# A change to a kernel

A Trainium2 kernel in raw Bass. Each change is traced through the code before it is run; then its result is given, and at the end why.

## The inputs

From the reference program:

~~~python
D_MODEL = 1024
BATCH = 1
SEQ = 2048
DEPTH = 1
N_MIXERS = 4
BLOCK = 128
EPS = 1e-6
SB_HEADS = 16
SB_HEAD_DIM = D_MODEL // SB_HEADS
SB_WIDTH = SB_HEADS * SB_HEAD_DIM
GM_WIDTH = 2 * D_MODEL
GM_CHUNK = 128
GM_GROUPS = 16
CV_WIDTH = 2 * D_MODEL
CV_KERNEL = 31
FX_HEADS = 16
FX_HEAD_DIM = D_MODEL // FX_HEADS
FX_WIDTH = FX_HEADS * FX_HEAD_DIM
kernel_name = "hybrid_sb_gmlp_conv_fox_trunk"
_drawn_inputs = setup_inputs
def setup_inputs(seed: int = 0) -> dict:
    key = jax.random.key(seed)
    ks = iter(jax.random.split(key, 32))
    nA, nB, nC, nD = _layer_counts()
    f32 = jnp.float32
    def nrm(shape, scale):
        return jax.random.normal(next(ks), shape, f32) * scale
    def gain(n, width):
        return 1.0 + nrm((n, width), 0.02)
    d_in = D_MODEL ** -0.5
    return {
        "x": nrm((BATCH, SEQ, D_MODEL), 1.0),
        "a_norm": gain(nA, D_MODEL),
        "a_w_in": nrm((nA, D_MODEL, 4 * SB_WIDTH), d_in),
        "a_w_out": nrm((nA, SB_WIDTH, D_MODEL), SB_WIDTH ** -0.5),
        "b_norm": gain(nB, D_MODEL),
        "b_w_in": nrm((nB, D_MODEL, 3 * GM_WIDTH), d_in),
        "b_v_ln_g": gain(nB, GM_WIDTH),
        "b_v_ln_b": nrm((nB, GM_WIDTH), 0.02),
        "b_w_s": nrm((nB, GM_GROUPS, GM_CHUNK, GM_CHUNK), GM_CHUNK ** -0.5),
        "b_b_s": 1.0 + nrm((nB, GM_GROUPS, GM_CHUNK), 0.1),
        "b_w_out": nrm((nB, GM_WIDTH, D_MODEL), GM_WIDTH ** -0.5),
        "c_norm": gain(nC, D_MODEL),
        "c_w_in": nrm((nC, D_MODEL, 3 * CV_WIDTH), d_in),
        "c_conv_w": nrm((nC, CV_KERNEL, CV_WIDTH), CV_KERNEL ** -0.5),
        "c_conv_b": nrm((nC, CV_WIDTH), 0.02),
        "c_ln_g": gain(nC, CV_WIDTH),
        "c_ln_b": nrm((nC, CV_WIDTH), 0.02),
        "c_w_out": nrm((nC, CV_WIDTH, D_MODEL), CV_WIDTH ** -0.5),
        "d_norm": gain(nD, D_MODEL),
        "d_w_in": nrm((nD, D_MODEL, 4 * FX_WIDTH + FX_HEADS), d_in),
        "d_b_f": 3.0 + nrm((nD, FX_HEADS), 0.5),
        "d_w_out": nrm((nD, FX_WIDTH, D_MODEL), FX_WIDTH ** -0.5),
        "final_norm": 1.0 + nrm((D_MODEL,), 0.02),
    }
def setup_inputs(seed=0):
    import zlib
    import numpy as np
    out = dict(_drawn_inputs(seed))
    spreads = {}
    factors = {'a_norm': 4.658, 'final_norm': 2.825}
    for name, (base, spread) in spreads.items():
        noise = np.random.default_rng([zlib.crc32(name.encode()), seed]).standard_normal(out[name].shape)
        drawn = base * np.exp(spread * noise) if base else spread * noise
        out[name] = __import__('jax').numpy.asarray(drawn.astype(out[name].dtype))
    for name, factor in factors.items():
        out[name] = (out[name] * factor).astype(out[name].dtype)
    return out
~~~

## The kernel

This version passes the check below. Parts that the changes do not touch are left out, as marked.

~~~python
import concourse.bass as bass
from concourse import mybir
from contextlib import ExitStack
F32 = mybir.dt.float32
F32R = mybir.dt.float32r
BF16 = mybir.dt.bfloat16
ALU = mybir.AluOpType
ACT = mybir.ActivationFunctionType
P = 128
S = 2048
D = 1024
H = 16
DH = D // H
KT = D // P
NB = S // P
CH = 512
NC = S // CH
CB = CH // P
EPS = 1e-6
Z_SCALE = DH ** -0.5
HD = D // 2
HH = H // 2
GB = 2
GT = GB * P
SCRATCH = 1024
KB = 1024
AT_IDENT = SCRATCH + 128
AT_HT_HI = AT_IDENT + 512
AT_HT_LO = AT_HT_HI + 64 * KB
BASE = AT_HT_LO + 64 * KB
AT_W = [(BASE + 8 * KB * b, BASE + 8 * KB * b + 4 * KB) for b in range(2)]
AT_Y = BASE + 16 * KB
AT_X = BASE + 24 * KB
AT_U = BASE + 32 * KB
AT_RT = BASE + 56 * KB
AT_DV = BASE + 68 * KB
AT_OST = BASE + 80 * KB
AT_A = BASE + 84 * KB
AT_B = BASE + 86 * KB
AT_MASK = BASE + 88 * KB
AT_VT = BASE + 90 * KB
AT_SMALL = AT_VT + 512
AT_WV = [(BASE, BASE + 16 * KB), (BASE + 32 * KB, BASE + 48 * KB)]
AT_XT = [BASE + 64 * KB, BASE + 68 * KB, BASE + 72 * KB]
AT_XROW = [BASE + 76 * KB, BASE + 84 * KB]
AT_VST = AT_OST
AT_JUNK = BASE + 92 * KB
AT_VFIRST = AT_U + 16 * KB
AT_PAIR = BASE + 76 * KB
AT_WSTAGE = [(BASE + a * KB, BASE + b * KB) for a, b in ((16, 24), (20, 28), (84, 76))]
RW = len(AT_WSTAGE)
AT_WO_HI = AT_HT_HI
AT_WO_LO = AT_HT_LO
AT_SLOT = [(AT_HT_HI + 32 * KB, AT_HT_HI + 40 * KB, AT_HT_LO + 32 * KB),
           (AT_HT_HI + 48 * KB, AT_HT_HI + 56 * KB, AT_HT_LO + 48 * KB)]
AT_SLOT += [(BASE + at * KB, BASE + (at + 8) * KB, BASE + (at + 16) * KB) for at in (0, 24, 48)]
AT_XAGAIN = [AT_HT_LO + 40 * KB, AT_HT_LO + 44 * KB, BASE + 72 * KB, BASE + 76 * KB]
AT_NORM_ROW = AT_HT_LO + 56 * KB
AT_JUNK2 = AT_HT_LO + 60 * KB
AT_STAT2 = AT_HT_LO + 62 * KB
def place(nc, name, shape, dt, offset):
    return nc.alloc_sbuf_tensor_at(name, shape, dt, offset=offset)
def as_f32(ap):
    return ap.bitcast(F32)
QPM = 3 * KT
LAST_G = KT - 2
def column_tiles():
    tiles = []
    for i in range(KT):
        tiles += [("k", i), ("q", i)]
        if i >= 2:
            tiles.append(("g", i - 2))
    return tiles + [("g", i) for i in range(LAST_G, KT)]
def projection_groups():
    number = {tile: n for n, tile in enumerate(TILES)}
    order = []
    for i in range(KT):
        k, q = number["k", i], number["q", i]
        order += [(k, 0), (q, 0), (k, 1)] if i == 0 else [(k, 0), (k, 1), (q, 0)]
        order += [(k, 2), (k, 3), (q, 1), (q, 2), (q, 3)]
        if i >= 2:
            order += [(number["g", i - 2], c) for c in range(NC)]
    first, last = number["g", LAST_G], number["g", KT - 1]
    return order + [(first, 2), (first, 0), (last, 2), (last, 0), (first, 1), (last, 1), (first, 3), (last, 3)]
TILES = column_tiles()
GROUPS = projection_groups()
NT = len(TILES)
NG = len(GROUPS)
GROUP_OF = {(TILES[t][0], TILES[t][1], c): g for g, (t, c) in enumerate(GROUPS)}
FIRST_G = [min(g for g, (t, _) in enumerate(GROUPS) if t == n) for n in range(NT)]
FINAL_G = [max(g for g, (t, _) in enumerate(GROUPS) if t == n) for n in range(NT)]
def stores_through(g):
    return sum(16 if TILES[t][0] == "g" else 32 for t, _ in GROUPS[:g + 1])
GATES_STORED = stores_through(NG - 1)
def column_tile_index(tile):
    kind, pair = tile
    return {"q": 0, "k": KT, "g": 2 * KT}[kind] + pair
STEPS = [(h, c, j, r) for h in range(H) for c in range(NC) for j in range(c, NC) for r in range(CB)]
HS = len(STEPS) // H
NS = len(STEPS)
LEAD_SCORES = 9
LEAD_TURN = 2
LEAD_SCAN = 6
RU, RZ, RT, RO, RP = 3, 2, 3, 2, 2
TURN_AFTER = 4
BEFORE = 4
LEAD_FILL = 6
FILL_NUM, FILL_DEN = 677, 200
def filled(n):
    made = BEFORE * QPM + LEAD_FILL * min(n + 1 + LEAD_SCORES, LEAD_SCORES)
    return min(made + max(n + 1, 0) * FILL_NUM // FILL_DEN, NG * QPM)
def done_step(g):
    n = -LEAD_SCORES - 1
    while filled(n) < (g + 1) * QPM:
        n += 1
    return n
DONE = [done_step(g) for g in range(NG)]
LOAD_W = {DONE[FINAL_G[t - 2]] + 1: t for t in range(2, NT)}
HI_W = {n + 5: t for n, t in LOAD_W.items()}
LO_W = {n + 7: t for n, t in LOAD_W.items()}
GROUPS_DONE = {n: [g for g in range(BEFORE, NG) if DONE[g] == n] for n in range(-LEAD_SCORES, NS + 8)}
WO_FROM = DONE[GROUP_OF["g", KT - 1, 1]] + 1
WO_AT = {WO_FROM + k: k for k in range(KT)}
def each_head(offsets):
    return {max(HS * h + at, -LEAD_SCORES): (h, j) for h in range(H) for j, at in enumerate(offsets) if h or j > 1}
PAIR_LOAD = each_head((-17, -14, -10, -3))
PAIR_DIF = each_head((-14, -11, -7, 0))
PAIR_HI = each_head((-12, -9, -5, 2))
PAIR_LO = each_head((-10, -7, -3, 4))
TG = S // GT
OUTM = GB * 2 * QPM
RG = len(AT_SLOT)
RX = len(AT_XAGAIN)
SHORT_FROM = DONE[GROUP_OF["g", KT - 1, 2]] + 1
LAST_K_FROM = NS - HS + 4 * CB + 3
REST_FROM = DONE[NG - 1] + 1
PIECE = 2
PIECES = KT // PIECE
PIECE_STEP = [SHORT_FROM + 4, SHORT_FROM + 8, SHORT_FROM + 12, LAST_K_FROM + 4] + [REST_FROM + at for at in (6, 7, 8, 10)]
LAST_PIECE_STEP = PIECE_STEP[-1] + 4
SUM_AT = {n: i for i, n in enumerate(PIECE_STEP)}
GATE_AT = {n + 2: i for i, n in enumerate(PIECE_STEP)}
LOW_AT = {n + 4: i for i, n in enumerate(PIECE_STEP)}
OUT_FROM = REST_FROM
OUT_FILL = 6
def out_filled(n):
    return min(max(n + 1 - OUT_FROM, 0) * OUT_FILL, OUTM)
def score_cols(m):
    _, c, j, r = STEPS[m]
    return r * P if j == c else 0
def sigma_block(m):
    _, c, j, r = STEPS[m]
    return CB - 1 - r if j == c else r
def turn_width(m):
    _, c, j, _ = STEPS[m]
    return (sigma_block(m) + 1) * P if j == c else CH
def chunk_end(m):
    h, c, j, r = STEPS[m]
    return NC * h + c if j == NC - 1 and r == CB - 1 else None
def inside(m):
    return 0 <= m < NS
CHAIN = 5
def rms_chain(nc, dve, chain, count, mean_sq, root, recip, tmp):
    def link(ins):
        nonlocal count
        ins.then_inc(chain, 1)
        count = count + 1
        dve.wait_ge(chain, count)
    link(nc.vector.reciprocal(recip, root))
    link(nc.vector.tensor_tensor(tmp, recip, recip, ALU.mult))
    link(nc.vector.tensor_tensor(tmp, tmp, mean_sq, ALU.mult))
    link(nc.vector.tensor_scalar(tmp, tmp, -0.5, 1.5, ALU.mult, ALU.add))
    link(nc.vector.tensor_tensor(recip, recip, tmp, ALU.mult))
    return count
def all_stages(nc, x, xT, a_norm, w_v, w_qkg, w_out, wo_low_parts, v_dram, qk_hi, qk_lo, g_dram, o_hi, o_lo,
                         final_norm, out):
    with ExitStack() as ctx:
        def sem(name):
            return ctx.enter_context(nc.semaphore(name))
        def sems(name, count):
            return [sem(f"{name}{n}") for n in range(count)]
        ident = place(nc, "ident", [P, P], F32, AT_IDENT)
# ... lines 183 to 197 left out
        v_first = place(nc, "v_first_rows", [NB, D], F32, AT_VFIRST)
# ... lines 199 to 209 left out
        rt_lo = [place(nc, f"r_turned_lo{n}", [P, CH], F32R, AT_RT + 4 * KB * n + 2 * KB) for n in range(RT)]
        o_st = [place(nc, f"o_stage{n}", [P, CH], F32, AT_OST + 2 * KB * n) for n in range(RO)]
        unbroken = place(nc, "unbroken", [P, CH], F32, AT_MASK)
        vT = place(nc, "v_first_T", [P, KT, NB], F32, AT_VT)
        wo_hi = place(nc, "wo_hi", [P, KT, D], F32R, AT_WO_HI)
        wo_raw = place(nc, "wo_raw", [P, KT, D], F32, AT_WO_HI)
        wo_lo = place(nc, "wo_lo", [P, KT, D], F32R, AT_WO_LO)
# ... lines 217 to 219 left out
        oa = [place(nc, f"o_part_hi{n}", [P, KT, GT], F32, at[0]) for n, at in enumerate(AT_SLOT)]
        ob = [place(nc, f"o_part_lo{n}", [P, KT, GT], F32, at[1]) for n, at in enumerate(AT_SLOT)]
# ... lines 222 to 229 left out
        def pb(name):
            return ctx.enter_context(nc.psum_tensor(name, [P, CH], F32))
        z_ps = [pb(f"z_ps{n}") for n in range(RZ)]
        t_ps = [pb(f"turn_ps{n}") for n in range(RT)]
        o_ps = pb("o_ps")
# ... lines 235 to 262 left out
        s_vfirst = sem("v_first_loaded")
        s_vturned = sem("v_first_turned")
        s_vT = sem("v_first_ready")
        s_wraw = sems("w_raw_loaded", 2)
        s_whi = sem("w_hi_ready")
        s_wlo = sem("w_lo_ready")
        s_p = sem("projected")
# ... lines 270 to 273 left out
        s_const = sem("constants_ready")
# ... lines 275 to 282 left out
        s_ost = sem("o_evacuated")
# ... lines 284 to 292 left out
        s_in = sems("group_loaded", RG)
        s_first = sem("first_group_last_k_loaded")
        s_psum = sem("piece_summed")
        s_pstart = sem("piece_started")
        s_pgated = sem("piece_gated")
        s_phigh = sem("piece_hi_ready")
        s_plow = sem("piece_lo_ready")
        s_sum = sem("group_parts_added")
        s_start = sem("group_started")
        s_gated = sem("group_gated")
        s_mhi = sem("gated_hi_ready")
        s_mlo = sem("gated_lo_ready")
# ... lines 305 to 316 left out
        def block_of(s):
            return s // CB, slice((s % CB) * P, (s % CB + 1) * P)
        def piece_ks(i):
            k = i % PIECES * PIECE
            return slice(k, k + PIECE)
        def y_banks(n):
            return y_ps[max(n - 1, 0) % len(y_ps)]
        def quarter(q):
            return slice(2 * q, 2 * q + 2)
        def v_stored(eng, v):
            eng.wait_ge(s_vout[v % 2], sum(32 if n % NB else 16 for n in range(v % 2, v + 1, 2)))
        def dv_free(eng, h, j):
            if h and j < NC - 1:
                eng.wait_ge(s_dvused, (NC - 1) * (h - 1) + j + 1)
            if h and j == NC - 1:
                eng.wait_ge(s_o, NC * h)
        with nc.Block() as block:
            @block.sync
            def _(sp):
                def load_x(s):
                    if s >= 2:
                        sp.wait_ge(s_sumsq, s - 1)
                    sp.dma_start(xrow[s % 2][:], x[s * P:(s + 1) * P, :]).then_inc(s_x[s % 2], 16)
                def load_xT(n):
                    if n >= 3:
                        sp.wait_ge(s_hlo, n - 2)
                    sp.dma_start(xt[n % 3][:], xT[n % NB]).then_inc(s_xT[n % 3], 16)
                def load_wv(f, q):
                    sp.dma_start(wv_raw[f][:, quarter(q), :], w_v[f, :, quarter(q), :]).then_inc(s_wvraw[f][q], 16)
                def load_pair(h, j):
                    d = NC * h + j
                    if d >= 2:
                        sp.wait_ge(s_dlo, d - 1)
                    blocks = slice(j * CB, (j + 1) * CB)
                    sp.dma_start(va[d % 2][:], v_dram[h, 0:P, blocks, :]).then_inc(s_va[d % 2], 16)
                    sp.dma_start(vb[d % 2][:], v_dram[h, 1:P + 1, blocks, :]).then_inc(s_va[d % 2], 16)
                def load_w(t):
                    if t >= 2:
                        sp.wait_ge(s_p, FINAL_G[t - 2] + 1)
                    sp.dma_start(w_raw[t % 2][:], w_qkg[column_tile_index(TILES[t])]).then_inc(s_wraw[t % 2], 16)
                def load_out_weight(k):
                    if k == 0:
                        sp.wait_ge(s_sumsq, NB)
                    if k >= RW:
                        sp.wait_ge(s_wost[k % RW], 16 * (k // RW))
                    sp.dma_start(stage_raw[k % RW][:], w_out[k * P:(k + 1) * P, :]).then_inc(s_woraw[k % RW], 16)
                def store_out_weight(k):
                    rows = slice(k * P, (k + 1) * P)
                    sp.wait_ge(s_wolo, k + 1)
                    sp.dma_start(wo_low_parts[rows, :], as_f32(stage_lo[k % RW][:])).then_inc(s_wost[k % RW], 16)
                def out_weights_stored(k):
                    for n in range(RW):
                        sp.wait_ge(s_wost[n], 16 * len(range(n, k + 1, RW)))
                def load_k(h, j):
                    sp.wait_ge(s_gst, stores_through(GROUP_OF["k", h // 2, j]))
                    if h:
                        sp.wait_ge(s_z, STEPS.index((h - 1, j, j, CB - 1)) + 1)
                    rows, cols = slice(D + h * DH, D + (h + 1) * DH), slice(j * CH, (j + 1) * CH)
                    sp.dma_start(as_f32(k_parts[0:DH, cols]), qk_hi[rows, cols]).then_inc(s_k[j], 16)
                    sp.dma_start(as_f32(k_parts[DH:P, cols]), qk_lo[rows, cols]).then_inc(s_k[j], 16)
                def load_q(h, c):
                    sp.wait_ge(s_gst, stores_through(GROUP_OF["q", h // 2, c]))
                    before = (h, c - 2) if c >= 2 else (h - 1, c + 2)
                    if before[0] >= 0:
                        sp.wait_ge(s_z, STEPS.index((*before, NC - 1, CB - 1)) + 1)
                    rows, cols = slice(h * DH, (h + 1) * DH), slice(c * CH, (c + 1) * CH)
                    for tile, top, bottom in ((q_parts, qk_hi, qk_lo), (q_swapped, qk_lo, qk_hi)):
                        sp.dma_start(as_f32(tile[c % 2][0:DH, :]), top[rows, cols]).then_inc(s_q[c % 2], 16)
                        sp.dma_start(as_f32(tile[c % 2][DH:P, :]), bottom[rows, cols]).then_inc(s_q[c % 2], 16)
                def chunk_stored(c):
                    sp.wait_ge(s_oout[c % RO], 32 * ((NC * (H - 1) + c) // RO + 1))
                def load_group(t, k, loaded):
                    rows, cols = slice(k.start * P, k.stop * P), slice(t * GT, (t + 1) * GT)
                    for tile, src in ((oa, o_hi), (ob, o_lo), (gt, g_dram)):
                        sp.dma_start(tile[t % RG][:, k, :], src[rows, cols].rearrange("(k p) t -> p k t", p=P)).then_inc(loaded, 16)
                def load_xy(b):
                    if b >= RX:
                        sp.wait_ge(s_stored[b % RX], 16 * (b // RX))
                    sp.dma_start(xy[b % RX][:], x[b * P:(b + 1) * P, :]).then_inc(s_xy[b % RX], 16)
# ... lines 396 to 440 left out
                for n in range(-LEAD_SCORES, NS):
# ... lines 442 to 486 left out
                    if n == REST_FROM:
                        sp.wait_ge(s_p, NG)
                        load_group(1, slice(0, KT), s_in[1])
                        sp.dma_start(norm_row[:], final_norm.rearrange("(a n) -> a n", a=1).to_broadcast([P, D])).then_inc(s_nrow, 16)
                    if n == NS - 2:
                        sp.wait_ge(s_z, NS)
# ... lines 493 to 495 left out
                    if n == NS - 1:
                        sp.wait_ge(s_t, NS)
                        load_group(3, slice(0, KT), s_in[3])
                sp.wait_ge(s_o, H * NC)
                load_xy(2)
                load_xy(3)
                chunk_stored(2)
                load_group(4, slice(0, KT), s_in[4])
                for t in range(RG, TG):
                    chunk_stored(t // GB)
                    sp.wait_ge(s_y, 2 * GB * (t - RG + 1))
                    load_group(t, slice(0, KT), s_in[t % RG])
                    for b in range(GB):
# ... lines 509 to 515 left out
            def _(pool):
                nc.gpsimd.memset(ident[:], 0.0).then_inc(s_ident, 1)
                pool.wait_ge(s_ident, 1)
                nc.gpsimd.affine_select(out=ident[:], in_=ident[:], compare_op=ALU.not_equal, fill=1.0, base=0,
                                        pattern=[[-1, P]], channel_multiplier=1).then_inc(s_ident, 1)
                nc.gpsimd.memset(unbroken[:], 1.0).then_inc(s_const, 1)
                pool.wait_ge(s_const, 1)
                nc.gpsimd.affine_select(out=unbroken[:], in_=unbroken[:], compare_op=ALU.is_ge, fill=0.0, base=0,
                                        pattern=[[-1, CH]], channel_multiplier=1).then_inc(s_const, 1)
                pool.wait_ge(s_norm, 16)
                for t in range(NT):
                    pool.wait_ge(s_wraw[t % 2], 16 * (t // 2 + 1))
                    for k in range(KT):
                        last = nc.gpsimd.tensor_scalar(w_raw[t % 2][:, k, :], w_raw[t % 2][:, k, :], norm_col[:, k:k + 1], None, ALU.mult)
                    last.then_inc(s_wnormed, 1)
                for t in range(2, TG):
                    pool.wait_ge(s_in[t % RG], 48 * (t // RG + 1))
                    nc.gpsimd.tensor_tensor(oa[t % RG][:], oa[t % RG][:], ob[t % RG][:], ALU.add).then_inc(s_sum, 1)
                    pool.wait_ge(s_sum, t - 1)
                    blocks = oa[t % RG][:].rearrange("p k (b t) -> p k b t", t=P)
                    start_v = vT[:, :, t * GB:(t + 1) * GB].unsqueeze(3).to_broadcast([P, KT, GB, P])
                    nc.gpsimd.tensor_tensor(blocks, blocks, start_v, ALU.add).then_inc(s_start, 1)
            @block.tensor
            def _(pe):
                def turn_scale(s):
                    c, tok = block_of(s)
                    pe.wait_ge(s_chain, CHAIN * (s + 1))
                    nc.tensor.transpose(row_ps[c][:, tok], scale[:, s:s + 1].to_broadcast([P, P]), ident[:]).then_inc(s_row, 1)
                def products(v, ks):
                    f, (c, tok) = v // NB, block_of(v % NB)
                    for k in ks:
                        for n, (a, b) in enumerate(((hT_hi, wv_hi[f]), (hT_hi, wv_lo[f]), (hT_lo, wv_hi[f]))):
                            last = nc.tensor.matmul(p_ps[v % 2][:], a[:, c, k, tok], b[:, k, :],
                                                    start=(k == 0 and n == 0), stop=(k == KT - 1 and n == 2))
                    return last
                for q in range(KT // 2):
                    pe.wait_ge(s_wvlo, q + 1)
                    for v in range(2):
# ... lines 554 to 556 left out
                        if q == KT // 2 - 1:
                            last.then_inc(s_v, 1)
                pe.wait_ge(s_ident, 2)
                for v in range(2, 2 * NB):
# ... lines 561 to 569 left out
                def project(start, stop):
                    for i in range(start, stop):
                        g, n = i // QPM, i % QPM
                        t, c = GROUPS[g]
                        if n == 0:
                            if g == FIRST_G[t]:
                                pe.wait_ge(s_wlo, t + 1)
                            if t < 2:
                                pe.wait_ge(s_hlo, NB + (c + 1) * CB)
                            if g < RP:
                                pe.wait_ge(s_vst, 2 * NB - RP + g + 1)
                            else:
                                pe.wait_ge(s_plo, g - RP + 1)
                        k, (a, b) = n // 3, ((w_hi, hT_hi), (w_hi, hT_lo), (w_lo, hT_hi))[n % 3]
                        last = nc.tensor.matmul(p_ps[g % RP][:], a[t % 2][:, k, :], b[:, c, k, :],
                                                start=(n == 0), stop=(n == QPM - 1))
                        if n == QPM - 1:
                            last.then_inc(s_p, 1)
# ... lines 588 to 601 left out
                def turn(m):
                    _, c, j, _ = STEPS[m]
                    r = sigma_block(m)
                    unit = (m // CB) % RU
                    pe.wait_ge(s_r, m - m % CB + CB)
                    for t in range(turn_width(m) // P):
                        lo = t * P if j == c else 0
                        last = nc.tensor.transpose(t_ps[m % RT][:, t * P:(t + 1) * P],
                                                   u_t[unit][t][:, r * P - lo:(r + 1) * P - lo], ident[:])
                    last.then_inc(s_t, 1)
                def weigh(m):
                    h, c, j, r = STEPS[m]
                    w = turn_width(m)
                    if c == 0 and r == 0:
                        pe.wait_ge(s_dlo, NC * h + j + 1)
                    begin, end = j == c and r == 0, j == NC - 1 and r == CB - 1
                    if begin and NC * h + c:
                        pe.wait_ge(s_ost, NC * h + c)
                    pe.wait_ge(s_lo, m + 1)
                    weights = dv_head[:, j * CB + sigma_block(m), :]
                    nc.tensor.matmul(o_ps[:, 0:w], weights, rt_hi[m % RT][:, 0:w], start=begin, stop=False)
                    last = nc.tensor.matmul(o_ps[:, 0:w], weights, rt_lo[m % RT][:, 0:w], start=False, stop=end)
                    if end:
                        last.then_inc(s_o, 1)
                    elif j == c and r == CB - 1:
                        last.then_inc(s_dvused, 1)
                def put_out(start, stop):
                    for i in range(start, stop):
# ... lines 630 to 639 left out
                        if i == OUTM:
                            pe.wait_ge(s_plow, 2 * PIECES)
                        if t >= 2 and i % OUTM == 0:
                            pe.wait_ge(s_mlo, t - 1)
# ... lines 644 to 651 left out
                        if m == QPM - 1:
                            last.then_inc(s_y, 1)
                project(0, filled(-LEAD_SCORES - 1))
                pe.wait_ge(s_vfirst, 16)
                for k in range(KT):
                    last = nc.tensor.transpose(t_ps[2][:, k * NB:(k + 1) * NB], v_first[:, k * P:(k + 1) * P], ident[0:NB, 0:NB])
                last.then_inc(s_vturned, 1)
                for n in range(-LEAD_SCORES, NS):
                    if inside(n + LEAD_SCORES):
                        scores(n + LEAD_SCORES)
                    if inside(n + LEAD_TURN):
                        if n + LEAD_TURN == RT - 1:
                            pe.wait_ge(s_vT, 1)
                        turn(n + LEAD_TURN)
                    project(filled(n - 1), filled(n))
# ... lines 667 to 669 left out
                pe.wait_ge(s_u, NS)
                pe.wait_ge(s_ost, H * NC)
                put_out(out_filled(NS - 1), TG * OUTM)
            @block.scalar
            def _(act):
                def square(s):
                    act.wait_ge(s_x[s % 2], 16 * (s // 2 + 1))
                    if s:
                        act.wait_ge(s_sumsq, s)
                    nc.scalar.activation(junk[:], xrow[s % 2][:], ACT.Square, accum_out=stat[:, s, 0:1]).then_inc(s_sumsq, 1)
                def root(s):
                    act.wait_ge(s_mean, s + 1)
                    nc.scalar.activation(stat[:, s, 2:3], stat[:, s, 1:2], ACT.Sqrt).then_inc(s_root, 1)
                def h_hi(n):
                    c, tok = block_of(n % NB)
                    if n < NB:
                        act.wait_ge(s_xT[n % 3], 16 * (n // 3 + 1))
                    else:
                        act.wait_ge(s_scaled, n - NB + 1)
                        act.wait_ge(s_v, n + 1)
                    nc.scalar.activation(hT_hi[:, c, :, tok], xt[n % 3][:], ACT.Copy).then_inc(s_hhi, 1)
                def wv_high(f, q):
                    act.wait_ge(s_wvraw[f][q], 16)
                    for k in range(2 * q, 2 * q + 2):
                        last = nc.scalar.activation(wv_hi[f][:, k, :], wv_raw[f][:, k, :], ACT.Copy, scale=norm_col[:, k:k + 1])
                    last.then_inc(s_wvhi, 1)
                def empty_v(v):
                    f, t = v // NB, v % NB
# ... lines 698 to 708 left out
                def dv_hi(h, j):
                    d = NC * h + j
                    act.wait_ge(s_dif, d + 1)
                    dv_free(act, h, j)
                    nc.scalar.activation(dv_head[:, j * CB:(j + 1) * CB, 0:DH], va[d % 2][:], ACT.Copy).then_inc(s_dhi, 1)
                def weight_hi(t):
                    act.wait_ge(s_wnormed, t + 1)
                    nc.scalar.activation(w_hi[t % 2][:], w_raw[t % 2][:], ACT.Copy).then_inc(s_whi, 1)
                def made_high(g):
                    kind = TILES[GROUPS[g][0]][0]
                    act.wait_ge(s_p, g + 1)
                    if g:
                        act.wait_ge(s_gst, stores_through(g - 1))
                    if kind == "g":
                        nc.scalar.activation(as_f32(made_hi[:]), p_ps[g % RP][:], ACT.Sigmoid).then_inc(s_phi, 1)
                    else:
                        nc.scalar.activation(made_hi[:], p_ps[g % RP][:], ACT.Copy).then_inc(s_phi, 1)
                def store_made(g):
                    t, c = GROUPS[g]
                    kind, pair = TILES[t]
                    cols = slice(c * CH, (c + 1) * CH)
                    row = pair * P + (D if kind == "k" else 0)
                    act.wait_ge(s_plo, g + 1)
                    if kind == "g":
                        act.dma_start(g_dram[row:row + P, cols], as_f32(made_lo[:])).then_inc(s_gst, 16)
                    else:
                        act.dma_start(qk_hi[row:row + P, cols], as_f32(made_hi[:])).then_inc(s_gst, 16)
                        act.dma_start(qk_lo[row:row + P, cols], as_f32(made_lo[:])).then_inc(s_gst, 16)
                def out_weight_hi(k):
                    act.wait_ge(s_woraw[k % RW], 16 * (k // RW + 1))
                    nc.scalar.activation(stage_hi[k % RW][:], stage_raw[k % RW][:], ACT.Copy).then_inc(s_wohi, 1)
                def out_weight_high(k):
                    act.wait_ge(s_woagain[k], 16)
                    nc.scalar.activation(wo_hi[:, k, :], wo_raw[:, k, :], ACT.Copy).then_inc(s_woparts, 1)
                def stick(m):
                    w = CH - score_cols(m)
                    act.wait_ge(s_z, m + 1)
                    nc.scalar.activation(u_t[(m // CB) % RU][STEPS[m][3]][:, 0:w], z_ps[m % RZ][:, 0:w],
                                         ACT.Sigmoid, scale=-Z_SCALE).then_inc(s_u, 1)
                def hi(m):
                    w = turn_width(m)
                    act.wait_ge(s_t, m + 1)
                    nc.scalar.activation(rt_hi[m % RT][:, 0:w], t_ps[m % RT][:, 0:w], ACT.Copy).then_inc(s_hi, 1)
                def empty(e):
                    act.wait_ge(s_o, e + 1)
                    if e >= RO:
                        act.wait_ge(s_oout[e % RO], 32 * (e // RO))
                    nc.scalar.activation(o_st[e % RO][:], o_ps[:], ACT.Copy).then_inc(s_ost, 1)
                def store_o(e):
                    h, c = e // NC, e % NC
                    rows, cols = slice(h * DH, (h + 1) * DH), slice(c * CH, (c + 1) * CH)
                    act.wait_ge(s_ost, e + 1)
                    act.dma_start(o_hi[rows, cols], o_st[e % RO][0:DH, :]).then_inc(s_oout[e % RO], 16)
                    act.dma_start(o_lo[rows, cols], o_st[e % RO][DH:P, :]).then_inc(s_oout[e % RO], 16)
                def piece_start(i):
                    t, k = i // PIECES, piece_ks(i)
                    act.wait_ge(s_psum, i + 1)
                    for j in range(k.start, k.stop):
                        for b in range(GB):
                            part = oa[t][:, j, b * P:(b + 1) * P]
                            first = t * GB + b
                            last = nc.scalar.activation(part, part, ACT.Identity, bias=vT[:, j, first:first + 1])
                    last.then_inc(s_pstart, 1)
                def piece_high(i):
                    t, k = i // PIECES, piece_ks(i)
                    act.wait_ge(s_pgated, i + 1)
                    nc.scalar.activation(m_hi[t][:, k, :], oa[t][:, k, :], ACT.Copy).then_inc(s_phigh, 1)
                def gated_high(t):
                    act.wait_ge(s_gated, t - 1)
                    nc.scalar.activation(m_hi[t % RG][:], oa[t % RG][:], ACT.Copy).then_inc(s_mhi, 1)
                def y_root(n):
                    act.wait_ge(s_ymean, n + 1)
                    nc.scalar.activation(stat2[:, n % RX, 2:3], stat2[:, n % RX, 1:2], ACT.Sqrt).then_inc(s_yroot, 1)
                def finish(n):
                    act.wait_ge(s_res, 2 * n + 2)
                    if n:
                        act.wait_ge(s_ysq, n)
                    nc.scalar.activation(junk2[:], xy[n % RX][:], ACT.Square, accum_out=stat2[:, n % RX, 0:1]).then_inc(s_ysq, 1)
                    y_root(n)
                    act.wait_ge(s_out, n + 1)
                    act.dma_start(out[n * P:(n + 1) * P, :], xy[n % RX][:]).then_inc(s_stored[n % RX], 16)
# ... lines 790 to 839 left out
                    made_high(g)
                    store_made(g)
                act.wait_ge(s_vturned, 1)
                nc.scalar.activation(vT[:].rearrange("p k b -> p (k b)"), t_ps[2][:, 0:KT * NB], ACT.Copy).then_inc(s_vT, 1)
                for v in range(2 * NB - 2, 2 * NB):
                    v_stored(act, v)
                for n in range(-LEAD_SCORES, LAST_PIECE_STEP + 1):
# ... lines 847 to 860 left out
                        weight_hi(HI_W[n])
                    if n in PAIR_HI:
                        dv_hi(*PAIR_HI[n])
                    if n in SUM_AT:
                        piece_start(SUM_AT[n])
                    if n in GATE_AT:
                        piece_high(GATE_AT[n])
                    if n - 4 in WO_AT:
                        out_weight_high(WO_AT[n - 4])
                for t in range(1, TG):
                    if t + 1 < TG:
                        gated_high(t + 1)
# ... lines 873 to 878 left out
            def _(dve):
                def mean(s):
                    dve.wait_ge(s_sumsq, s + 1)
                    nc.vector.tensor_scalar(stat[:, s, 1:2], stat[:, s, 0:1], 1.0 / D, EPS, ALU.mult, ALU.add).then_inc(s_mean, 1)
                def chain(s):
                    dve.wait_ge(s_root, s + 1)
                    rms_chain(nc, dve, s_chain, CHAIN * s, stat[:, s, 1:2], stat[:, s, 2:3], scale[:, s:s + 1], stat[:, s, 3:4])
                def scaled(s):
                    n = NB + s
                    c, tok = block_of(s)
                    dve.wait_ge(s_xT[n % 3], 16 * (n // 3 + 1))
                    dve.wait_ge(s_row, s + 1)
                    row = row_ps[c][:, tok].unsqueeze(1).to_broadcast([P, KT, P])
                    nc.vector.tensor_tensor(xt[n % 3][:], xt[n % 3][:], row, ALU.mult).then_inc(s_scaled, 1)
                def h_lo(n):
                    c, tok = block_of(n % NB)
                    dve.wait_ge(s_hhi, n + 1)
                    nc.vector.tensor_tensor(hT_lo[:, c, :, tok], xt[n % 3][:], as_f32(hT_hi[:, c, :, tok]),
                                            ALU.subtract).then_inc(s_hlo, 1)
                def wv_low(f, q):
                    dve.wait_ge(s_wvhi, 4 * f + q + 1)
                    for k in range(2 * q, 2 * q + 2):
                        last = nc.vector.scalar_tensor_tensor(wv_lo[f][:, k, :], wv_raw[f][:, k, :], norm_col[:, k:k + 1],
                                                              as_f32(wv_hi[f][:, k, :]), ALU.mult, ALU.subtract)
                    last.then_inc(s_wvlo, 1)
                def dif(h, j):
                    d = NC * h + j
                    dve.wait_ge(s_va[d % 2], 32 * (d // 2 + 1))
                    nc.vector.tensor_tensor(va[d % 2][:], vb[d % 2][:], va[d % 2][:], ALU.subtract).then_inc(s_dif, 1)
                def dv_low(h, j):
                    d = NC * h + j
                    dve.wait_ge(s_dhi, d + 1)
                    blocks = slice(j * CB, (j + 1) * CB)
                    nc.vector.tensor_tensor(dv_head[:, blocks, DH:P], va[d % 2][:], as_f32(dv_head[:, blocks, 0:DH]),
                                            ALU.subtract).then_inc(s_dlo, 1)
                def out_weight_lo(k):
                    dve.wait_ge(s_wohi, k + 1)
                    nc.vector.tensor_tensor(stage_lo[k % RW][:], stage_raw[k % RW][:], as_f32(stage_hi[k % RW][:]),
                                            ALU.subtract).then_inc(s_wolo, 1)
                def weight_lo(t):
                    dve.wait_ge(s_whi, t + 1)
                    nc.vector.tensor_tensor(w_lo[t % 2][:], w_raw[t % 2][:], as_f32(w_hi[t % 2][:]), ALU.subtract).then_inc(s_wlo, 1)
                def made_low(g):
                    kind = TILES[GROUPS[g][0]][0]
                    dve.wait_ge(s_phi, g + 1)
                    if kind == "g":
                        nc.vector.tensor_tensor(as_f32(made_lo[:]), p_ps[g % RP][:], as_f32(made_hi[:]), ALU.mult).then_inc(s_plo, 1)
                    else:
                        nc.vector.tensor_tensor(made_lo[:], p_ps[g % RP][:], as_f32(made_hi[:]), ALU.subtract).then_inc(s_plo, 1)
                def scan(m):
                    _, c, j, r = STEPS[m]
                    u = u_t[(m // CB) % RU][r][:, 0:CH - score_cols(m)]
                    start, other, op = 1.0, unbroken[:, 0:CH - score_cols(m)], ALU.max
                    if j != c:
                        other, op = u, ALU.min
                        w = CH - score_cols(m - CB)
                        start = u_t[(m // CB - 1) % RU][r][:, w - 1:w]
                        dve.wait_ge(s_r, m - CB + 1)
                    dve.wait_ge(s_u, m + 1)
                    nc.vector.tensor_tensor_scan(u, u, other, start, ALU.mult, op).then_inc(s_r, 1)
                def lo(m):
                    w = turn_width(m)
                    dve.wait_ge(s_hi, m + 1)
                    nc.vector.tensor_tensor(rt_lo[m % RT][:, 0:w], t_ps[m % RT][:, 0:w],
                                            as_f32(rt_hi[m % RT][:, 0:w]), ALU.subtract).then_inc(s_lo, 1)
                def piece_sum(i):
                    t, k = i // PIECES, piece_ks(i)
                    dve.wait_ge(s_in[t], 48)
                    if i == PIECES - 1:
                        dve.wait_ge(s_first, 48)
                    nc.vector.tensor_tensor(oa[t][:, k, :], oa[t][:, k, :], ob[t][:, k, :], ALU.add).then_inc(s_psum, 1)
                def piece_gate(i):
                    t, k = i // PIECES, piece_ks(i)
                    dve.wait_ge(s_pstart, i + 1)
                    nc.vector.tensor_tensor(oa[t][:, k, :], oa[t][:, k, :], gt[t][:, k, :], ALU.mult).then_inc(s_pgated, 1)
                def piece_low(i):
                    t, k = i // PIECES, piece_ks(i)
                    dve.wait_ge(s_phigh, i + 1)
                    nc.vector.tensor_tensor(m_lo[t][:, k, :], oa[t][:, k, :], as_f32(m_hi[t][:, k, :]), ALU.subtract).then_inc(s_plow, 1)
                def gated(t):
                    dve.wait_ge(s_start, t - 1)
                    nc.vector.tensor_tensor(oa[t % RG][:], oa[t % RG][:], gt[t % RG][:], ALU.mult).then_inc(s_gated, 1)
                def gated_low(t):
                    dve.wait_ge(s_mhi, t - 1)
                    nc.vector.tensor_tensor(m_lo[t % RG][:], oa[t % RG][:], as_f32(m_hi[t % RG][:]), ALU.subtract).then_inc(s_mlo, 1)
                def residual(n, f):
                    if f == 0:
                        dve.wait_ge(s_xy[n % RX], 16 * (n // RX + 1))
                    dve.wait_ge(s_y, 2 * n + f + 1)
                    cols = slice(f * CH, (f + 1) * CH)
                    nc.vector.tensor_tensor(xy[n % RX][:, cols], y_banks(n)[f][:], xy[n % RX][:, cols], ALU.add).then_inc(s_res, 1)
                def norm_block(n, parts=1):
                    st = stat2[:, n % RX]
                    dve.wait_ge(s_ysq, n + parts)
                    if parts == 2:
                        nc.vector.tensor_tensor(st[:, 0:1], st[:, 0:1], last_sum[:], ALU.add).then_inc(s_ylast, 1)
                        dve.wait_ge(s_ylast, 1)
                    nc.vector.tensor_scalar(st[:, 1:2], st[:, 0:1], 1.0 / D, EPS, ALU.mult, ALU.add).then_inc(s_ymean, 1)
                    dve.wait_ge(s_yroot, n + 1)
                    rms_chain(nc, dve, s_ychain, CHAIN * n, st[:, 1:2], st[:, 2:3], st[:, 3:4], st[:, 0:1])
                    for f in range(parts):
                        cols = slice(f * D // parts, (f + 1) * D // parts)
                        nc.vector.scalar_tensor_tensor(xy[n % RX][:, cols], xy[n % RX][:, cols], st[:, 3:4], norm_row[:, cols],
                                                       ALU.mult, ALU.mult).then_inc(s_out, 1)
                nc.vector.memset(zeros[:], 0.0).then_inc(s_zero, 1)
                wv_low(0, 0)
                h_lo(0)
                h_lo(1)
                wv_low(0, 1)
# ... lines 988 to 1017 left out
                for g in range(2, BEFORE):
                    made_low(g)
                dve.wait_ge(s_const, 2)
                for n in range(-LEAD_SCORES, LAST_PIECE_STEP + 1):
                    for g in GROUPS_DONE.get(n - 2, []):
# ... lines 1023 to 1032 left out
                        dv_low(*PAIR_LO[n])
                    if n in SUM_AT:
                        piece_sum(SUM_AT[n])
                    if n in GATE_AT:
                        piece_gate(GATE_AT[n])
                    if n in LOW_AT:
                        piece_low(LOW_AT[n])
                    for f in range(2):
                        if n == OUT_FROM + (f + 1) * QPM // OUT_FILL + 1:
                            residual(0, f)
                dve.wait_ge(s_nrow, 16)
                for t in range(1, TG):
                    if t + 1 < TG:
                        gated(t + 1)
                        gated_low(t + 1)
                    for n in range(GB * (t - 1), GB * t):
                        if n:
                            residual(n, 0)
                            residual(n, 1)
                        norm_block(n)
                for n in range(GB * (TG - 1), NB):
                    residual(n, 0)
                    residual(n, 1)
                    norm_block(n, parts=1 if n < NB - 1 else 2)
def stick_breaking_layer(nc, x, xT, a_norm, w_v, w_qkg, w_out, final_norm, out):
    def scratch(name, shape, dt):
        return nc.dram_tensor(name, shape, dt, kind="Internal").ap()
    v_dram = scratch("v_rows", [H, P + 1, NB, DH], F32)
    qk_hi = scratch("qk_hi_cols", [2 * D, S], F32)
    qk_lo = scratch("qk_lo_cols", [2 * D, S], F32)
    g_dram = scratch("gate_cols", [D, S], F32)
    o_hi = scratch("o_hi_cols", [D, S], F32)
    o_lo = scratch("o_lo_cols", [D, S], F32)
    wo_low_parts = scratch("w_out_lo_rows", [D, D], F32)
    all_stages(nc, x, xT, a_norm, w_v, w_qkg, w_out, wo_low_parts, v_dram, qk_hi, qk_lo, g_dram, o_hi, o_lo, final_norm, out)
def kernel(**inputs):
# ... lines 1069 to 1085 left out
    args = [nc.dram_tensor(name, a.shape, mybir.dt.from_np(a.dtype), kind="ExternalInput").ap() for name, a in arrays.items()]
    out = nc.dram_tensor("out", (S, D), F32, kind="ExternalOutput").ap()
# ... lines 1088 to 1091 left out
~~~

## The check

Each version is built for the chip and then run in the instruction-level simulator with its race detector on. The run must end, and the outputs must be finite and agree with the reference within bounds. A version can fail by a data race, a semaphore race, a deadlock, NaN or inf, wrong values, a read of memory that it has not written, or a refusal by the build. The simulator fills memory that was never written with NaN and refuses most reads of bytes that still belong to an earlier tile.

## Change 1, to the kernel above

~~~diff
--- before.py
+++ after.py
@@ -39,7 +39,7 @@
 AT_B = BASE + 86 * KB
 AT_MASK = BASE + 88 * KB
 AT_VT = BASE + 90 * KB
-AT_SMALL = AT_VT + 512
+AT_SMALL = AT_VT + KB
 AT_WV = [(BASE, BASE + 16 * KB), (BASE + 32 * KB, BASE + 48 * KB)]
 AT_XT = [BASE + 64 * KB, BASE + 68 * KB, BASE + 72 * KB]
 AT_XROW = [BASE + 76 * KB, BASE + 84 * KB]
@@ -121,6 +121,7 @@
 GROUPS_DONE = {n: [g for g in range(BEFORE, NG) if DONE[g] == n] for n in range(-LEAD_SCORES, NS + 8)}
 WO_FROM = DONE[GROUP_OF["g", KT - 1, 1]] + 1
 WO_AT = {WO_FROM + k: k for k in range(KT)}
+WO_HIGH_AT = {WO_FROM + 6 + k: k for k in range(KT)}
 def each_head(offsets):
     return {max(HS * h + at, -LEAD_SCORES): (h, j) for h in range(H) for j, at in enumerate(offsets) if h or j > 1}
 PAIR_LOAD = each_head((-17, -14, -10, -3))
@@ -136,11 +137,11 @@
 REST_FROM = DONE[NG - 1] + 1
 PIECE = 2
 PIECES = KT // PIECE
-PIECE_STEP = [SHORT_FROM + 4, SHORT_FROM + 8, SHORT_FROM + 12, LAST_K_FROM + 4] + [REST_FROM + at for at in (6, 7, 8, 10)]
-LAST_PIECE_STEP = PIECE_STEP[-1] + 4
+PIECE_STEP = [SHORT_FROM + 8, SHORT_FROM + 11, SHORT_FROM + 14, LAST_K_FROM + 4] + [REST_FROM + at for at in (6, 7, 8, 10)]
+LAST_PIECE_STEP = PIECE_STEP[-1] + 2
 SUM_AT = {n: i for i, n in enumerate(PIECE_STEP)}
-GATE_AT = {n + 2: i for i, n in enumerate(PIECE_STEP)}
-LOW_AT = {n + 4: i for i, n in enumerate(PIECE_STEP)}
+HIGH_AT = {n + 1: i for i, n in enumerate(PIECE_STEP)}
+LOW_AT = {n + 2: i for i, n in enumerate(PIECE_STEP)}
 OUT_FROM = REST_FROM
 OUT_FILL = 6
 def out_filled(n):
@@ -210,7 +211,7 @@
         rt_lo = [place(nc, f"r_turned_lo{n}", [P, CH], F32R, AT_RT + 4 * KB * n + 2 * KB) for n in range(RT)]
         o_st = [place(nc, f"o_stage{n}", [P, CH], F32, AT_OST + 2 * KB * n) for n in range(RO)]
         unbroken = place(nc, "unbroken", [P, CH], F32, AT_MASK)
-        vT = place(nc, "v_first_T", [P, KT, NB], F32, AT_VT)
+        vT = place(nc, "v_first_T", [P, H, NB], F32, AT_VT)
         wo_hi = place(nc, "wo_hi", [P, KT, D], F32R, AT_WO_HI)
         wo_raw = place(nc, "wo_raw", [P, KT, D], F32, AT_WO_HI)
         wo_lo = place(nc, "wo_lo", [P, KT, D], F32R, AT_WO_LO)
@@ -263,6 +264,7 @@
         s_vfirst = sem("v_first_loaded")
         s_vturned = sem("v_first_turned")
         s_vT = sem("v_first_ready")
+        s_below = sem("v_first_zeros_below_ready")
         s_wraw = sems("w_raw_loaded", 2)
         s_whi = sem("w_hi_ready")
         s_wlo = sem("w_lo_ready")
@@ -293,12 +295,10 @@
         s_in = sems("group_loaded", RG)
         s_first = sem("first_group_last_k_loaded")
         s_psum = sem("piece_summed")
-        s_pstart = sem("piece_started")
         s_pgated = sem("piece_gated")
         s_phigh = sem("piece_hi_ready")
         s_plow = sem("piece_lo_ready")
-        s_sum = sem("group_parts_added")
-        s_start = sem("group_started")
+        s_sum = sem("group_summed")
         s_gated = sem("group_gated")
         s_mhi = sem("gated_hi_ready")
         s_mlo = sem("gated_lo_ready")
@@ -528,13 +528,6 @@
                     for k in range(KT):
                         last = nc.gpsimd.tensor_scalar(w_raw[t % 2][:, k, :], w_raw[t % 2][:, k, :], norm_col[:, k:k + 1], None, ALU.mult)
                     last.then_inc(s_wnormed, 1)
-                for t in range(2, TG):
-                    pool.wait_ge(s_in[t % RG], 48 * (t // RG + 1))
-                    nc.gpsimd.tensor_tensor(oa[t % RG][:], oa[t % RG][:], ob[t % RG][:], ALU.add).then_inc(s_sum, 1)
-                    pool.wait_ge(s_sum, t - 1)
-                    blocks = oa[t % RG][:].rearrange("p k (b t) -> p k b t", t=P)
-                    start_v = vT[:, :, t * GB:(t + 1) * GB].unsqueeze(3).to_broadcast([P, KT, GB, P])
-                    nc.gpsimd.tensor_tensor(blocks, blocks, start_v, ALU.add).then_inc(s_start, 1)
             @block.tensor
             def _(pe):
                 def turn_scale(s):
@@ -653,8 +646,8 @@
                             last.then_inc(s_y, 1)
                 project(0, filled(-LEAD_SCORES - 1))
                 pe.wait_ge(s_vfirst, 16)
-                for k in range(KT):
-                    last = nc.tensor.transpose(t_ps[2][:, k * NB:(k + 1) * NB], v_first[:, k * P:(k + 1) * P], ident[0:NB, 0:NB])
+                for h in range(H):
+                    last = nc.tensor.transpose(t_ps[2][0:DH, h * NB:(h + 1) * NB], v_first[:, h * DH:(h + 1) * DH], ident[0:NB, 0:NB])
                 last.then_inc(s_vturned, 1)
                 for n in range(-LEAD_SCORES, NS):
                     if inside(n + LEAD_SCORES):
@@ -750,25 +743,21 @@
                     act.wait_ge(s_t, m + 1)
                     nc.scalar.activation(rt_hi[m % RT][:, 0:w], t_ps[m % RT][:, 0:w], ACT.Copy).then_inc(s_hi, 1)
                 def empty(e):
+                    h, c = e // NC, e % NC
                     act.wait_ge(s_o, e + 1)
                     if e >= RO:
                         act.wait_ge(s_oout[e % RO], 32 * (e // RO))
-                    nc.scalar.activation(o_st[e % RO][:], o_ps[:], ACT.Copy).then_inc(s_ost, 1)
+                    for r in range(CB):
+                        b = c * CB + r
+                        last = nc.scalar.activation(o_st[e % RO][:, r * P:(r + 1) * P], o_ps[:, r * P:(r + 1) * P], ACT.Identity,
+                                                    bias=vT[:, h, b:b + 1])
+                    last.then_inc(s_ost, 1)
                 def store_o(e):
                     h, c = e // NC, e % NC
                     rows, cols = slice(h * DH, (h + 1) * DH), slice(c * CH, (c + 1) * CH)
                     act.wait_ge(s_ost, e + 1)
                     act.dma_start(o_hi[rows, cols], o_st[e % RO][0:DH, :]).then_inc(s_oout[e % RO], 16)
                     act.dma_start(o_lo[rows, cols], o_st[e % RO][DH:P, :]).then_inc(s_oout[e % RO], 16)
-                def piece_start(i):
-                    t, k = i // PIECES, piece_ks(i)
-                    act.wait_ge(s_psum, i + 1)
-                    for j in range(k.start, k.stop):
-                        for b in range(GB):
-                            part = oa[t][:, j, b * P:(b + 1) * P]
-                            first = t * GB + b
-                            last = nc.scalar.activation(part, part, ACT.Identity, bias=vT[:, j, first:first + 1])
-                    last.then_inc(s_pstart, 1)
                 def piece_high(i):
                     t, k = i // PIECES, piece_ks(i)
                     act.wait_ge(s_pgated, i + 1)
@@ -840,7 +829,9 @@
                     made_high(g)
                     store_made(g)
                 act.wait_ge(s_vturned, 1)
-                nc.scalar.activation(vT[:].rearrange("p k b -> p (k b)"), t_ps[2][:, 0:KT * NB], ACT.Copy).then_inc(s_vT, 1)
+                nc.scalar.activation(vT[0:DH].rearrange("p h b -> p (h b)"), t_ps[2][0:DH, 0:H * NB], ACT.Copy).then_inc(s_vT, 1)
+                act.wait_ge(s_vT, 1)
+                act.wait_ge(s_below, 1)
                 for v in range(2 * NB - 2, 2 * NB):
                     v_stored(act, v)
                 for n in range(-LEAD_SCORES, LAST_PIECE_STEP + 1):
@@ -861,12 +852,10 @@
                         weight_hi(HI_W[n])
                     if n in PAIR_HI:
                         dv_hi(*PAIR_HI[n])
-                    if n in SUM_AT:
-                        piece_start(SUM_AT[n])
-                    if n in GATE_AT:
-                        piece_high(GATE_AT[n])
-                    if n - 4 in WO_AT:
-                        out_weight_high(WO_AT[n - 4])
+                    if n in HIGH_AT:
+                        piece_high(HIGH_AT[n])
+                    if n in WO_HIGH_AT:
+                        out_weight_high(WO_HIGH_AT[n])
                 for t in range(1, TG):
                     if t + 1 < TG:
                         gated_high(t + 1)
@@ -949,14 +938,17 @@
                     nc.vector.tensor_tensor(oa[t][:, k, :], oa[t][:, k, :], ob[t][:, k, :], ALU.add).then_inc(s_psum, 1)
                 def piece_gate(i):
                     t, k = i // PIECES, piece_ks(i)
-                    dve.wait_ge(s_pstart, i + 1)
+                    dve.wait_ge(s_psum, i + 1)
                     nc.vector.tensor_tensor(oa[t][:, k, :], oa[t][:, k, :], gt[t][:, k, :], ALU.mult).then_inc(s_pgated, 1)
                 def piece_low(i):
                     t, k = i // PIECES, piece_ks(i)
                     dve.wait_ge(s_phigh, i + 1)
                     nc.vector.tensor_tensor(m_lo[t][:, k, :], oa[t][:, k, :], as_f32(m_hi[t][:, k, :]), ALU.subtract).then_inc(s_plow, 1)
+                def group_sum(t):
+                    dve.wait_ge(s_in[t % RG], 48 * (t // RG + 1))
+                    nc.vector.tensor_tensor(oa[t % RG][:], oa[t % RG][:], ob[t % RG][:], ALU.add).then_inc(s_sum, 1)
                 def gated(t):
-                    dve.wait_ge(s_start, t - 1)
+                    dve.wait_ge(s_sum, t - 1)
                     nc.vector.tensor_tensor(oa[t % RG][:], oa[t % RG][:], gt[t % RG][:], ALU.mult).then_inc(s_gated, 1)
                 def gated_low(t):
                     dve.wait_ge(s_mhi, t - 1)
@@ -981,6 +973,7 @@
                         nc.vector.scalar_tensor_tensor(xy[n % RX][:, cols], xy[n % RX][:, cols], st[:, 3:4], norm_row[:, cols],
                                                        ALU.mult, ALU.mult).then_inc(s_out, 1)
                 nc.vector.memset(zeros[:], 0.0).then_inc(s_zero, 1)
+                nc.vector.memset(vT[DH:P], 0.0).then_inc(s_below, 1)
                 wv_low(0, 0)
                 h_lo(0)
                 h_lo(1)
@@ -1033,8 +1026,7 @@
                         dv_low(*PAIR_LO[n])
                     if n in SUM_AT:
                         piece_sum(SUM_AT[n])
-                    if n in GATE_AT:
-                        piece_gate(GATE_AT[n])
+                        piece_gate(SUM_AT[n])
                     if n in LOW_AT:
                         piece_low(LOW_AT[n])
                     for f in range(2):
@@ -1043,13 +1035,15 @@
                 dve.wait_ge(s_nrow, 16)
                 for t in range(1, TG):
                     if t + 1 < TG:
+                        group_sum(t + 1)
                         gated(t + 1)
-                        gated_low(t + 1)
                     for n in range(GB * (t - 1), GB * t):
                         if n:
                             residual(n, 0)
                             residual(n, 1)
                         norm_block(n)
+                        if n % GB == 0 and t + 1 < TG:
+                            gated_low(t + 1)
                 for n in range(GB * (TG - 1), NB):
                     residual(n, 0)
                     residual(n, 1)
~~~

### Trace

**Step 1. The diff, in order.**
- `AT_SMALL` moves from `AT_VT + 512` to `AT_VT + KB`.
- `WO_HIGH_AT` is new: weight rounding at `WO_FROM + 6 + k`, formerly `WO_FROM + 4 + k`.
- `PIECE_STEP`, `LAST_PIECE_STEP` and `LOW_AT` change; `HIGH_AT` is new; `GATE_AT` goes.
- `vT` becomes `[P, H, NB]`.
- `s_below` is new; `s_pstart` and `s_start` go; `s_sum` stays.
- Pool loses its group loop.
- PE makes 16 transposes into `t_ps[2][0:DH, ...]`.
- `empty` becomes four Identity activations with a `vT` bias; `piece_start` goes.
- ACT fills `vT[0:DH]` and waits on `s_vT` and `s_below`; `piece_high` and `out_weight_high` move.
- DVE gates on `s_psum`/`s_sum`, gains `group_sum` and a memset of `vT[DH:P]`, and runs `gated_low` after the first `norm_block` of a pair.

**Step 2. Space.** `vT` takes 16*16*4 = 1024 bytes, BASE+90 KB to BASE+91 KB. The small tensors start there and had 1.5 KB before `AT_JUNK` at BASE+92 KB; now they have 1 KB. Their placements are left out. The visible shapes suggest `stat` 256 bytes (16 blocks, 4 columns), `scale` 64 and `norm_col` 32; `zeros` is not visible. The top of memory does not move. BASE is 1664 + 131072 = 132736 bytes, and junk starts at 226944, below 229376. A small residual doubt stays with the sizes not printed.

**Step 3. Does the early memset hit a live buffer?** It writes BASE+90..91 KB at kernel start. Neighbours: weights to 64 KB, `AT_XT` 64..76, `AT_XROW` 76..80 and 84..88, `AT_VST` 80..84, mask 88..90. Slots end at 72 KB, `AT_XAGAIN` at 80 KB. None touches it. Partition start 64 is a quadrant start.

**Step 4. Who writes each byte of `vT` before the first bias read?** Partitions 0..63 come from the ACT Copy, with `s_vT` at 1; 64..127 come from the memset, with `s_below` at 1. ACT runs `act.wait_ge(s_vT, 1)` and `act.wait_ge(s_below, 1)` before its main loop, which holds `empty`. The same-engine read after write is covered by a semaphore too.

**Step 5. The transposes.** Input `v_first[:, h*DH:(h+1)*DH]` is [16, 64] and identity [16, 16]; the output is [64, 16] at columns 16h. For h=0 these are 0..15, h=7 112..127, h=15 240..255, all inside 512 fp32 of one bank. ACT reads 0:256 of partitions 0:64, exactly what was written, after `s_vturned`. `turn(2)`, the next user of `t_ps[2]`, waits on `s_vT`. Columns 128..255 are newly written here. Could an earlier user such as `row_ps` share the bank? Its placement is left out. PE has waited by then on `s_plo` 2 (group 3), `s_hlo` 28 and `s_vfirst`; whether that covers every earlier reader of those columns cannot be settled from the printed lines.

**Step 6. Is the added value right?** Formerly channel row `k*128+p`, block `t*GB+b`, received `vT[p,k,block]`. Now head h, row p<64 receives `vT[p,h,c*CB+r]`, that is `v_first[block, h*64+p]`, on columns `r*P` of chunk c. `store_o` sends that to row `h*64+p`, columns `c*512 + r*128`. For e=0: blocks 0..3; e=30 (h=7,c=2): blocks 8..11; e=63: blocks 12..15. The lower 64 partitions get zero, and `oa + ob` adds the start once. Both old additions are gone, so there is neither doubling nor omission.

**Step 7. `empty` ordering.** Four activations cover all 512 columns and only the last increments `s_ost`. The Trainium skill gives ScalarE as strict FIFO, and the increment is on an engine instruction, so it stands for all four. PE's wait `s_ost >= NC*h + c` and the store's wait keep their counts. A [P,1] bias and a PSUM input are legal on ACT; the output is SBUF fp32.

**Step 8. Steps by number.** HS = 40, NS = 640. `DONE[95]`: 96+54+(n+1)*677//200 >= 2304 gives n = 636, so `REST_FROM` = 637. `DONE[90]` = 600, so `SHORT_FROM` = 601; `LAST_K_FROM` = 619; `DONE[93]` = 622, so `WO_FROM` = 623. Pieces sum at 609, 612, 615, 623, 643, 644, 645, 647; high one later; low two later. Keys are distinct and ascending. The loops end at 649, formerly 651. The last low is exactly 649. `residual(0, f)` falls at 642 and 646. The last attention work is step 639 and the last group's `n - 2` is 638. Lags of `empty` and `store_o` are left out, but ten steps remain after 639.

**Step 9. Can the piece steps deadlock?** DVE at 609 sums, waits `s_psum` 1, gates; ACT at 610 waits `s_pgated` 1; DVE at 611 waits `s_phigh` 1. At 645 DVE does sum 6, gate 6, then low 4, which needs ACT's step 644, which needs DVE's 643. At 647 low 6 needs ACT's 646, which needs DVE's 645. Each wait between ACT and DVE points to an earlier step; the former code had ACT waiting on DVE within the same step. Loads for pieces 0..2 are needed later than before, others at the same step. Piece 3 still waits `s_first`.

**Step 10. Weight rounding.** It runs at 629..636. `put_out` starts at 637 (`OUT_FROM`), and its weight waits are left out. PE at 637 would wait for ACT at 636 or earlier, whose visible operands come from PE turns no later than that. No cycle appears.

**Step 11. Groups 2..7.** `group_sum(2)` waits `s_in[2] >= 48` and raises `s_sum` to 1; `gated(2)` waits 1. For t=5, `s_in[0] >= 96`; SP's load waits `s_y >= 4`, from group 0. For t=7, `s_in[2] >= 96` and `s_sum` reaches 6. The old `gated` waited at this same DVE position on a Pool chain behind the same load, so SP and DVE gain no new dependency. DVE's read-after-write is closed by `s_sum`, which the Trainium skill's VectorE page requires between adjacent operations.

**Step 12. Does the late `gated_low` starve PE?** At loop t=1: `norm_block(0)`, then `gated_low(2)`, then `residual(1)`. PE's group 2 needs `s_mlo` 1; `residual(1)` needs only group 0. At t=4, `gated_low(5)` follows `norm_block(6)`, while `residual(7)` needs group 3, whose low part was made at t=2. At t=6, `gated_low(7)` gives `s_mlo` 6, group 7's need. ACT issues `gated_high(t+1)` at the head of loop t, before `finish`, after `s_gated`; the `norm_block` wait for `s_ysq` is therefore reachable. Slot reload waits `s_y`, which follows `s_mlo`, so the delayed reads of `oa` are covered.

**Step 13. Removed semaphores.** `s_start` and `s_pstart` have no remaining use in the printed lines; `gated` and `piece_gate` now name `s_sum` and `s_psum`. Pool ends after the weight scaling, and nothing visible waits on its old loop.

**Step 14. Weighing.** No fault follows from the printed lines. The riskiest new access is the bias read of all 128 partitions of `vT`, closed by the `s_vT` and `s_below` waits. Small doubts remain over the unseen small-tensor sizes and the wider use of `t_ps[2]`. The forecast is a pass.

Verdict before the run: it passes the check (chance of passing: 87 in 100).

### Result

The version passed the check. It also gave the right result on a Trainium2 chip.

## Why change 1 passed

A near version failed with a data race:

~~~text
RaceCondition: Serialization hazard (Pool instruction with Q7 core 4 writing SBUF partitions 64-79 then Pool instruction with Q7 core 0 writing SBUF partitions 64-79): the earlier instruction is Pool instruction #9 and engine Pool is only synchronized with Pool instructions through #8 when the current instruction issues; two Q7 cores both reading, or both writing, the same 16 SBUF partitions at the same time can corrupt data and hang the Pool engine (seen on trn2 hardware). Make the Pool engine wait for the earlier instruction's completion before it issues the current one.
Earlier instruction:
[cut]
~~~

From that version to this one:

~~~diff
--- before.py
+++ after.py
@@ -265,4 +265,5 @@
         s_vturned = sem("v_first_turned")
         s_vT = sem("v_first_ready")
+        s_below = sem("v_first_zeros_below_ready")
         s_wraw = sems("w_raw_loaded", 2)
         s_whi = sem("w_hi_ready")
@@ -522,5 +523,4 @@
                 nc.gpsimd.affine_select(out=unbroken[:], in_=unbroken[:], compare_op=ALU.is_ge, fill=0.0, base=0,
                                         pattern=[[-1, CH]], channel_multiplier=1).then_inc(s_const, 1)
-                nc.gpsimd.memset(vT[DH:P], 0.0).then_inc(s_const, 1)
                 pool.wait_ge(s_norm, 16)
                 for t in range(NT):
@@ -832,5 +832,5 @@
                 nc.scalar.activation(vT[0:DH].rearrange("p h b -> p (h b)"), t_ps[2][0:DH, 0:H * NB], ACT.Copy).then_inc(s_vT, 1)
                 act.wait_ge(s_vT, 1)
-                act.wait_ge(s_const, 3)
+                act.wait_ge(s_below, 1)
                 for v in range(2 * NB - 2, 2 * NB):
                     v_stored(act, v)
@@ -974,4 +974,5 @@
                                                        ALU.mult, ALU.mult).then_inc(s_out, 1)
                 nc.vector.memset(zeros[:], 0.0).then_inc(s_zero, 1)
+                nc.vector.memset(vT[DH:P], 0.0).then_inc(s_below, 1)
                 wv_low(0, 0)
                 h_lo(0)
~~~

The easiest place to break is the zero fill of partitions 64 to 127 of `vT`, which `empty` now reads as a bias over all 128. Here VectorE writes it: `nc.vector.memset(vT[DH:P], 0.0).then_inc(s_below, 1)`. ACT runs `act.wait_ge(s_below, 1)` before its main loop.

The near version put that memset on Pool, directly after the `affine_select` on `unbroken`, with no wait between. Counted from the operand's start partition, core 4 of the 128-partition `affine_select` writes partitions 64-79. Core 0 of a memset starting at 64 writes the same partitions. The message reports exactly core 4, then core 0. Its instruction text is cut, so the pair is read from the code: `vT[DH:P]` is the only printed Pool operand starting at 64, and the diff to the passing version moves only that memset and its wait. The tensors differ; the shared SBUF partitions are the fault.

The deciding rule comes from the message: Pool must wait for the earlier instruction's completion before it issues one in which a different core would also read, or also write, the same 16 partitions. In this version every printed Pool operand starts at partition 0, so core numbers stay aligned. The move to VectorE, not the semaphore's name, removes the hazard. The simulator passed and the chip result was right.

The trace in hindsight. Step 4 rightly named the writers of both halves of `vT` and ACT's two waits, but the near version had the same cover through `s_const`, so that step does not tell the two versions apart. `DONE[95]` = 636 (96+54+2156 = 2306, against 2302 one step earlier); the pieces sum at 609 to 647; `s_sum` and `s_mlo` end at 6.

The trace never said why the memset's engine matters; step 3 noted only that partition 64 is a quadrant start.

Steps 2, 5, 8, 10 and 12 rested partly on left-out lines: small-tensor sizes, `row_ps` placement, the `empty` lags, `put_out` waits and the `finish` calls. The pass settles these doubts for the simulator; the chip run gave the right result, which is no proof for every timing there.

To carry over. When a change adds a Pool instruction whose operand starts at a partition other than its neighbours', map the Q7 cores from each start partition and look for a wait on the earlier instruction's completion, even when the tensors are different.
